# A change to a kernel

A Trainium2 kernel in raw Bass for eight cores. Each change is traced through the code before it is run; then its result is given, and at the end why.

## The inputs

From the reference program:

~~~python
D_MODEL = 1024
BATCH = 8
SEQ = 2048
DEPTH = 4
CHUNK = 64
Q_BLOCK = 128
EPS = 1e-6
NEG_INF = -1e30
FOX_HEADS = 8
FOX_HEAD_DIM = 64
FOX_WIDTH = FOX_HEADS * FOX_HEAD_DIM
CONV_WIDTH = D_MODEL - FOX_WIDTH
CONV_TAPS = 3
FOX_GATE_BIAS_MEAN = 2.0
AB_IN_COLS = 3 * FOX_WIDTH + FOX_HEADS + 3 * CONV_WIDTH
HGRN_HEADS = 8
HGRN_HEAD_DIM = D_MODEL // HGRN_HEADS
HGRN_WIDTH = HGRN_HEADS * HGRN_HEAD_DIM
C_IN_COLS = 4 * HGRN_WIDTH
FFN_HIDDEN = -(-8 * D_MODEL // (3 * 256)) * 256
N_AB_LAYERS = (DEPTH + 1) // 2
N_C_LAYERS = DEPTH // 2
kernel_name = "hybrid_fox_shortconv_hgrn2_trunk"
def setup_inputs(seed: int = 0) -> dict:
    key = jax.random.key(seed)
    ks = jax.random.split(key, 14)
    f32 = jnp.float32
    def w(k, shape, fan_in):
        return jax.random.normal(k, shape, f32) * (fan_in ** -0.5)
    def gain(k, shape):
        return 1.0 + 0.02 * jax.random.normal(k, shape, f32)
    return {
        "x": jax.random.normal(ks[0], (BATCH, SEQ, D_MODEL), f32),
        "norm_mix": gain(ks[1], (DEPTH, D_MODEL)),
        "norm_ffn": gain(ks[2], (DEPTH, D_MODEL)),
        "final_norm": gain(ks[3], (D_MODEL,)),
        "ab_w_in": w(ks[4], (N_AB_LAYERS, D_MODEL, AB_IN_COLS), D_MODEL),
        "fox_f_bias": FOX_GATE_BIAS_MEAN + 0.5 * jax.random.normal(ks[5], (N_AB_LAYERS, FOX_HEADS), f32),
        "conv_w": w(ks[6], (N_AB_LAYERS, CONV_TAPS, CONV_WIDTH), CONV_TAPS),
        "ab_w_out": w(ks[7], (N_AB_LAYERS, D_MODEL, D_MODEL), D_MODEL),
        "c_w_in": w(ks[8], (N_C_LAYERS, D_MODEL, C_IN_COLS), D_MODEL),
        "c_lower_bounds": 0.5 * jax.random.normal(ks[9], (N_C_LAYERS, HGRN_WIDTH), f32),
        "c_head_norm": gain(ks[10], (N_C_LAYERS, HGRN_WIDTH)),
        "c_w_out": w(ks[11], (N_C_LAYERS, HGRN_WIDTH, D_MODEL), HGRN_WIDTH),
        "ffn_w_in": w(ks[12], (DEPTH, D_MODEL, 2 * FFN_HIDDEN), D_MODEL),
        "ffn_w_out": w(ks[13], (DEPTH, FFN_HIDDEN, D_MODEL), FFN_HIDDEN),
    }
~~~

## The kernel

This version passes the check below. Parts that the changes do not touch are left out, as marked.

~~~python
import contextlib
import numpy as np
import concourse.bass as bass
import concourse.mybir as mybir
from concourse.bass_utils import run_bass_kernel_spmd
F32 = mybir.dt.float32
BF16 = mybir.dt.bfloat16
AF = mybir.ActivationFunctionType
ALU = mybir.AluOpType
S = 2048
D = 1024
NKC = 8
# ... lines 13 to 36 left out
K_ONES = 128
# ... lines 38 to 61 left out
        self.res = list(res)
class Tracker:
# ... lines 64 to 70 left out
    def _wait(self, eng, reads, writes):
# ... lines 72 to 77 left out
        for so, v in deps.items():
            if so is eng and eng.skip_self:
                continue
            if eng.waited.get(so, 0) >= v:
# ... lines 82 to 84 left out
    def op(self, eng, fn, reads=(), writes=()):
        if self.plan:
            return
        self._wait(eng, reads, writes)
        inst = fn()
        eng.cnt += 1
        inst.then_inc(eng.sem, 1)
        for r in reads:
            r.readers[eng] = eng.cnt
        for w in writes:
            w.writers[eng] = eng.cnt
    def dma(self, q, so, fn, reads=(), writes=()):
# ... lines 97 to 99 left out
        inst = fn()
# ... lines 101 to 106 left out
def flat_res(*items):
    out = []
    for it in items:
        if isinstance(it, Res):
            out.append(it)
        elif isinstance(it, Buf):
            out.extend(it.res)
        else:
            for x in it:
                out.extend(flat_res(x))
    return out
def build(layers, final, n_ab, n_c, n_ffn, comps=("mix", "ffn")):
    nc = bass.Bass("TRN2", target_bir_lowering=False)
    es = contextlib.ExitStack()
    T = Tracker()
# ... lines 122 to 140 left out
    with es:
        def sb(name, shape, dt):
            return es.enter_context(nc.sbuf_tensor(name, list(shape), dt))
# ... lines 144 to 150 left out
        hmid = sb("hmid", [128, 16], F32)
        gsc = sb("gsc", [128, 2, 3, 16], F32)
        ps = es.enter_context(nc.psum_tensor("ps", [128, 8, 512], F32))
        psf = ps[:, :, :].rearrange("p b c -> p (b c)")
        PE = Eng(nc, es, "pe", nc.tensor, skip_self=True)
        ACT = Eng(nc, es, "act", nc.scalar)
        DVE = Eng(nc, es, "dve", nc.vector)
# ... lines 158 to 173 left out
        bank = [Res(f"bank{i}") for i in range(8)]
        ring_res = [Res(f"ring{i}") for i in range(RING_BYTES // GRAN)]
        small_res = Res("small")
        deriv_res = Res("deriv")
        cst_res = Res("cst")
        hmid_res = Res("hmid")
# ... lines 180 to 192 left out
        onesb = cst[:, K_ONES:K_ONES + 128]
# ... lines 194 to 198 left out
        class WStream:
# ... lines 200 to 220 left out
            def _pump(self):
                while self.i_issue < len(self.plan):
                    key, src, a, b = self.plan[self.i_issue]
# ... lines 224 to 233 left out
                    dst = ring[:, off // 2:off // 2 + a * b]
                    res = ring_res[off // GRAN:(off + nb) // GRAN]
                    k = i % RING_SEMS
                    T.dma(POOL, ring_sems[k], lambda: nc.gpsimd.dma_start(out=dst, in_=src),
# ... lines 238 to 241 left out
            def get(self, key, src, a, b):
                if T.plan:
                    self.plan.append((key, src, a, b))
                    bf = Buf(ring[:, 0:a * b].rearrange("p (a b) -> p a b", a=a), [ring_res[0]])
                    bf.widx = -1
                    return bf
                i = self.i_get
                self.i_get += 1
                assert self.plan[i][0] == key, (self.plan[i][0], key)
                if i not in self.slots:
                    self._pump()
                return self.slots.pop(i)
# ... lines 254 to 263 left out
        def proj_fm(w, c0, m, banks):
            for kc in range(NKC):
                def fn():
                    inst = None
                    for tt in range(4):
                        inst = nc.tensor.matmul(ps[0:m, banks[tt], :], lhsT=w.ap[:, kc, c0:c0 + m],
                                                rhs=hT[:, kc, tt * 512:(tt + 1) * 512],
                                                start=(kc == 0), stop=(kc == NKC - 1))
                    return inst
                T.op(PE, fn, reads=flat_res(w, h_res[kc]), writes=[bank[b] for b in banks])
        def proj_tile(w, c0, m, b, t):
            def fn():
                inst = None
                for kc in range(NKC):
                    inst = nc.tensor.matmul(ps[0:m, b, :], lhsT=w.ap[:, kc, c0:c0 + m],
                                            rhs=hT[:, kc, t * 512:(t + 1) * 512],
                                            start=(kc == 0), stop=(kc == NKC - 1))
                return inst
            T.op(PE, fn, reads=flat_res(w, ht_res[t]), writes=[bank[b]])
        class Norm:
# ... lines 284 to 295 left out
            def ss(self, t, c):
# ... lines 297 to 304 left out
                if c == NKC - 1:
                    rs = self.rs[t % 2]
# ... lines 307 to 311 left out
            def apply(self, n=NKC):
                while self.todo and n:
                    n -= 1
                    t, c = self.todo.pop(0)
                    sl = slice(t * 512, (t + 1) * 512)
                    rs = self.rs[t % 2]
                    fin = self.gcol == C_GFIN
                    dst = xT if fin else hT
# ... lines 320 to 325 left out
            def store(self, t, c=0, n=NKC):
                sl = slice(t * 512, (t + 1) * 512)
# ... lines 328 to 330 left out
        class Ready:
            def __init__(self):
                self.left = []
            def need(self, t):
                while self.left and self.left[0][0] <= t:
                    self.left.pop(0)[1]()
            def hint(self):
                if len(self.left) == 1:
                    self.left.pop(0)[1]()
        def first_norm(gcol):
# ... lines 341 to 346 left out
            rd = Ready()
            rd.left = [(t, lambda t=t: tile(t)) for t in range(4)]
            return rd
        class OutProj:
# ... lines 351 to 355 left out
            def step(self, banks):
                t, dc = divmod(self.i, NKC)
                b = banks[self.nb % len(banks)]
                self.nb += 1
                w = self.w[dc // 2]
                cs = slice((dc % 2) * 128, (dc % 2) * 128 + 128)
                nk = self.nk
                parts = [(0, nk)] if dc else [(0, nk - 1), (nk - 1, nk)]
                for j0, j1 in parts:
                    rr = [self.rhs(j, t) for j in range(j0, j1)]
                    def fn():
                        inst = None
                        for j in range(j0, j1):
                            inst = nc.tensor.matmul(ps[:, b, :], lhsT=w.ap[:, j, cs], rhs=rr[j - j0].ap,
                                                    start=(j == 0), stop=(j == nk - 1))
                        return inst
                    T.op(PE, fn, reads=flat_res(w, rr), writes=[bank[b]])
                sl = slice(t * 512, (t + 1) * 512)
                T.op(DVE, lambda: nc.vector.tensor_tensor(out=xT[:, dc, sl], in0=xT[:, dc, sl], in1=ps[:, b, :], op=ALU.add),
                     reads=[bank[b], x_res[dc][t]], writes=[x_res[dc][t]])
                self.nm.square(t, dc)
                self.nm.apply(1)
                if self.i >= 2:
                    self.nm.ss(*divmod(self.i - 2, NKC))
                self.i += 1
            def run(self, banks):
                while self.i < 32:
                    self.step(banks)
                rd = Ready()
                def tail():
                    self.nm.apply()
                    self.nm.ss(3, 6)
                    self.nm.ss(3, 7)
                    self.nm.apply()
                rd.left = [(3, tail)]
                return rd
        def load_wout(units, src):
            out = []
            for dcp in range(4):
                bf = ubuf(units[dcp], 1, shape=("p (a b) -> p a b", dict(a=8)))
                dst = ubuf(units[dcp], 1)
                s_ = src(dcp)
                T.dma(POOL, sem_wo[dcp], lambda: nc.gpsimd.dma_start(out=dst.ap, in_=s_), writes=dst.res)
                out.append(bf)
            return out
        def ffn(gl, fi, rd, gnext):
# ... lines 402 to 405 left out
            for hc in range(NHC):
# ... lines 407 to 437 left out
                if hc == n0 - 1:
                    for dcp in range(4):
                        wo = W.get(("ffn_out", gl, dcp), ffn_out_d[fi, dcp][:, 0:n0 * 256], n0, 256)
                        for dcl in range(2):
                            dc = dcp * 2 + dcl
                            b0 = 4 * dcl
                            for j in range(n0):
                                a = ubuf(j, 1)
                                def fn():
                                    inst = None
                                    for tt in range(4):
                                        inst = nc.tensor.matmul(ps[:, b0 + tt, :], lhsT=wo.ap[:, j, dcl * 128:(dcl + 1) * 128],
                                                                rhs=a.ap[:, tt * 512:(tt + 1) * 512],
                                                                start=(j == 0), stop=(j == n0 - 1))
                                    return inst
# ... lines 453 to 459 left out
        def fox_layer(gl, ai, rd, gnext):
# ... lines 461 to 480 left out
            T.op(ACT, lambda: nc.scalar.activation(out=v4(F0.ap), in_=ps[0:8, 0:4, :], func=AF.Exp,
                                                   scale=-1.0, bias=nfb),
# ... lines 483 to 493 left out
            T.op(DVE, lambda: nc.vector.tensor_tensor(out=F1.ap, in0=F0.ap, in1=chl.ap[:, 1, :], op=ALU.subtract),
# ... lines 495 to 502 left out
            for j in range(4):
# ... lines 504 to 508 left out
                else:
                    wcx = W.get(("ab_conv_cx", gl, j), ab_cx_d[ai, j], NKC, 256)
# ... lines 511 to 515 left out
                T.op(DVE, lambda: nc.vector.tensor_tensor(out=v4(Zb.ap[:, 2:S + 2]), in0=v4(T0.ap),
                                                          in1=ps[:, b0:b0 + 4, :], op=ALU.mult),
                     reads=flat_res(T0, bank[b0:b0 + 4]), writes=Zb.res)
                wb = W.get(("ab_conv_b", gl, j), ab_cb_d[ai, j], NKC, 128)
# ... lines 520 to 522 left out
                T.op(DVE, lambda: nc.vector.tensor_scalar(out=Yb.ap, in0=Zb.ap[:, 0:S], scalar1=cw(0), scalar2=None,
                                                          op0=ALU.mult),
                     reads=flat_res(Zb, small_res), writes=Yb.res)
                T.op(DVE, lambda: nc.vector.scalar_tensor_tensor(out=Yb.ap, in0=Zb.ap[:, 1:S + 1], scalar=cw(1),
                                                                 in1=Yb.ap, op0=ALU.mult, op1=ALU.add),
                     reads=flat_res(Zb, Yb, small_res), writes=Yb.res)
                T.op(DVE, lambda: nc.vector.scalar_tensor_tensor(out=Yb.ap, in0=Zb.ap[:, 2:S + 2], scalar=cw(2),
                                                                 in1=Yb.ap, op0=ALU.mult, op1=ALU.add),
                     reads=flat_res(Zb, Yb, small_res), writes=Yb.res)
                T.op(DVE, lambda: nc.vector.tensor_tensor(out=v4(bout[j].ap), in0=v4(Yb.ap), in1=ps[:, a0:a0 + 4, :],
                                                          op=ALU.mult),
# ... lines 534 to 544 left out
            def pair_fillers(g):
                s2 = (g % 2) * 2
                watt = W.get(("ab_att", gl, g), ab_att_d[ai, g], NKC, 384)
                fl = []
                for which, c0, dst in ((0, 0, qaug), (1, 128, kaug)):
                    for half in range(2):
                        for kc in range(NKC):
                            def fn(kc=kc, half=half, c0=c0):
                                def mm():
                                    inst = None
                                    for t2 in range(2):
                                        tt = half * 2 + t2
                                        inst = nc.tensor.matmul(ps[:, 5 + t2, :], lhsT=watt.ap[:, kc, c0:c0 + 128],
                                                                rhs=hT[:, kc, tt * 512:(tt + 1) * 512],
                                                                start=(kc == 0), stop=(kc == NKC - 1))
                                    return inst
                                T.op(PE, mm, reads=flat_res(watt, h_res[kc]), writes=bank[5:7])
                            fl.append(fn)
                        for hh in range(2):
                            def fe(hh=hh, half=half, which=which, dst=dst):
                                o = dst[s2 + hh].ap[0:64, half * 1024:(half + 1) * 1024].rearrange("p (a b) -> p a b", a=2)
                                i_ = ps[hh * 64:hh * 64 + 64, 5:7, :]
                                if which == 0:
                                    T.op(DVE, lambda: nc.vector.tensor_scalar(out=o, in0=i_, scalar1=0.125, scalar2=None,
                                                                              op0=ALU.mult),
                                         reads=bank[5:7], writes=dst[s2 + hh].res)
                                else:
                                    T.op(DVE, lambda: nc.vector.tensor_copy(out=o, in_=i_),
                                         reads=bank[5:7], writes=dst[s2 + hh].res)
                            fl.append(fe)
                for qd in range(4):
                    for t4 in range(4):
                        def fv(qd=qd, t4=t4):
# ... lines 578 to 586 left out
                            T.op(PE, mm, reads=flat_res(watt, h_res), writes=[bank[7]])
                        fl.append(fv)
                    for hh in range(2):
# ... lines 590 to 594 left out
                        fl.append(fve)
                for hh in range(2):
# ... lines 597 to 604 left out
                    fl.append(fr)
                fl.append(lambda: W.release(watt))
                return fl
            steps = []
            for qt in range(4):
                for j in range(4 * qt + 4):
                    r = j - 4 * qt
                    steps.append((qt, j, 128 * r if r > 0 else 0, r >= 0))
            for f in pair_fillers(0):
                f()
            for g in range(4):
# ... lines 616 to 618 left out
                for hh in range(2):
# ... lines 620 to 622 left out
                    def emit_s(si):
                        qt, j, off, diag = steps[si]
                        sbk = sbanks[si % 3]
                        def fn():
                            inst = nc.tensor.matmul(ps[:, sbk, off:512], lhsT=kaug[i].ap[0:70, j * 128:(j + 1) * 128],
                                                    rhs=qaug[i].ap[0:70, qt * 512 + off:(qt + 1) * 512],
                                                    start=True, stop=(not diag))
                            if diag:
                                inst = nc.tensor.matmul(ps[:, sbk, off:off + 128], lhsT=ident, rhs=maskneg,
                                                        start=False, stop=True)
                            return inst
                        T.op(PE, fn, reads=flat_res(kaug[i], qaug[i], cst_res), writes=[bank[sbk]])
                    def emit_norm(qt):
                        ob = 3 + qt % 2
                        T.op(ACT, lambda: nc.scalar.activation(out=rb.ap, in_=ps[64:128, ob, :], func=AF.Ln),
                             reads=[bank[ob]], writes=rb.res)
                        T.op(ACT, lambda: nc.scalar.activation(out=rb.ap, in_=rb.ap, func=AF.Exp, scale=-1.0),
                             reads=rb.res, writes=rb.res)
                        T.op(DVE, lambda: nc.vector.tensor_tensor(
                            out=aout[h // 2].ap[(h % 2) * 64:(h % 2) * 64 + 64, qt * 512:(qt + 1) * 512],
                            in0=ps[0:64, ob, :], in1=rb.ap, op=ALU.mult),
                            reads=flat_res(bank[ob], rb), writes=aout[h // 2].res)
                    emit_s(0)
                    emit_s(1)
                    for si, (qt, j, off, diag) in enumerate(steps):
# ... lines 648 to 651 left out
                        ob = 3 + qt % 2
                        T.op(ACT, lambda: nc.scalar.activation(out=pt.ap[:, off:512], in_=ps[:, sbk, off:512],
                                                               func=AF.Exp),
# ... lines 655 to 657 left out
                        T.op(PE, lambda: nc.tensor.matmul(ps[:, ob, off:512], lhsT=vaug[i].ap[:, j, :],
                                                          rhs=pt.ap[:, off:512], start=(j == 0), stop=(j == 4 * qt + 3)),
                             reads=flat_res(pt, vaug[i]), writes=[bank[ob]])
# ... lines 661 to 663 left out
                        if j == 4 * qt + 3:
                            deferred.append((2, qt))
                    for _, q in deferred:
                        emit_norm(q)
                for f in fillers:
                    f()
            rhs = lambda j, t: abuf((17 + j if j < 4 else 9 + j) * 4096 + t * 1024, 1024)
            op = OutProj(wout, 8, rhs, gnext, [6, 7], 8)
            return op.run([0, 1, 2, 3, 4, 5])
        def hgrn_layer(gl, ci, rd, gnext):
            gj = gl // 2
# ... lines 675 to 682 stand in the diff
            AB, BB, CB = [abuf(o, 8 * KB, F32) for o in (AB0, BB0, CB0)]
            CB3 = CB.ap.rearrange("p (c t) -> p c t", t=128)
            QT = lambda h, q: quarter(QT0, (4 * h + q) % 6)
            G = lambda h, q: quarter(G0, (4 * h + q) % 6)
            KT = lambda q: quarter(KT0, q)
            VO = lambda h, q: quarter(VO0 + h * 4096, q)
            OT = [ubuf(h, 1) for h in range(8)]
            Wb = [abuf(W0 + i * 512, 512, F32) for i in range(4)]
            SB = [abuf(SB0 + i * 256, 256) for i in range(8)]
            b7bf = psf[:, 7 * 512:7 * 512 + 256].bitcast(BF16)
            pend = []
            nbank = [0]
            def pump(fl):
                if fl:
                    mm, evac = fl.pop(0)
                    b = nbank[0] % 3
                    nbank[0] += 1
                    mm(b)
                    pend.append((evac, b))
                    if len(pend) > 1:
                        e, eb = pend.pop(0)
                        e(eb)
            def flush():
                while pend:
                    e, eb = pend.pop(0)
                    e(eb)
            def proj_items(key, src, h, evac):
                w = W.get((key, gl, h), src, NKC, 128)
                fl = []
                for q in range(4):
                    def mm(b, q=q):
                        def fn():
                            inst = None
                            for kc in range(NKC):
                                inst = nc.tensor.matmul(ps[:, b, :], lhsT=w.ap[:, kc, :],
                                                        rhs=hT[:, kc, q * 512:(q + 1) * 512],
                                                        start=(kc == 0), stop=(kc == NKC - 1))
                            return inst
                        T.op(PE, fn, reads=flat_res(w, h_res), writes=[bank[b]])
                        if q == 3:
                            W.release(w)
                    fl.append((mm, lambda b, q=q: evac(b, q)))
                return fl
            def f_items(h):
                def evac(b, q):
                    dst = quarter(AB0, q, 1, F32)
                    T.op(ACT, lambda: nc.scalar.activation(out=dst.ap, in_=ps[:, b, :], func=AF.Sigmoid),
                         reads=[bank[b]], writes=dst.res)
                return proj_items("c_f", c_f_d[ci, h], h, evac)
            def g_items(h):
                def evac(b, q):
                    dst = G(h, q)
                    T.op(ACT, lambda: nc.scalar.activation(out=dst.ap, in_=ps[:, b, :], func=AF.Silu),
                         reads=[bank[b]], writes=dst.res)
                return proj_items("c_g", c_g_d[ci, h], h, evac)
            def q_items(h):
                noml = deriv[:, DV_NOML + gj * 8 + h:DV_NOML + gj * 8 + h + 1]
                def evac(b, q):
                    dst = QT(h, q)
                    e = quarter(BB0, q, 1, F32)
                    T.op(DVE, lambda: nc.vector.scalar_tensor_tensor(out=dst.ap, in0=ps[:, b, :], scalar=noml,
                                                                     in1=e.ap, op0=ALU.mult, op1=ALU.mult),
                         reads=flat_res(bank[b], e, deriv_res), writes=dst.res)
                return proj_items("c_q", c_q_d[ci, h], h, evac)
            def v_items(pair, part, parts):
                n = 8 // parts
                w = W.get(("c_v", gl, pair, part), c_v_d[ci, pair], NKC, 256)
                fl = []
                for i in range(n):
                    t2 = part * n + i
                    def mm(b, t2=t2, i=i):
                        def fn():
                            inst = None
                            for k in range(2):
                                o = ps[:, b, :].rearrange("p (a k e) -> p a k e", a=2, k=2)[:, :, k, :]
                                tt = 2 * t2 + k
                                for kc in range(NKC):
                                    inst = nc.tensor.matmul(o, lhsT=hT[:, kc, tt * 128:(tt + 1) * 128],
                                                            rhs=w.ap[:, kc, :].rearrange("p (a e) -> p a e", a=2),
                                                            start=(kc == 0), stop=(kc == NKC - 1))
                            return inst
                        T.op(PE, fn, reads=flat_res(w, h_res), writes=[bank[b]])
                        if i == n - 1:
                            W.release(w)
                    def evac(b, t2=t2):
                        o = Uf[:, 2 * pair * 2048:(2 * pair + 2) * 2048].rearrange("p (a x) -> p a x", a=2)[
                            :, :, t2 * 256:(t2 + 1) * 256]
                        res = [r for a in range(2) for r in abuf((2 * pair + a) * 4096 + t2 * 512, 512).res]
                        T.op(ACT, lambda: nc.scalar.copy(out=o, in_=ps[:, b, :].rearrange("p (a x) -> p a x", a=2)),
# ... lines 772 to 782 stand in the diff
                init = 0.0 if half == 0 else CB.ap[:, 1023:1024]
# ... lines 784 to 811 stand in the diff
                                                                 op0=ALU.add, op1=ALU.mult),
# ... lines 813 to 819 stand in the diff
                    in1=gsc[:, h % 2, 0, 4 * q:4 * q + n].rearrange("p (c o) -> p c o", o=1).broadcast_to([128, n, 128]),
# ... lines 821 to 827 stand in the diff
                    for i in range(n):
                        inst = nc.tensor.transpose(b7bf[:, i * 128:(i + 1) * 128], ke.ap[:, i * 128:(i + 1) * 128], ident)
                    return inst
                T.op(PE, fnt, reads=flat_res(ke, cst_res), writes=[bank[7]])
                def fna():
                    inst = None
                    for i in range(4):
                        c0 = i * 128
                        nc.tensor.matmul(ps[0:64, 5, c0:c0 + 128], lhsT=kt.ap[:, c0:c0 + 64],
                                         rhs=qt.ap[:, c0:c0 + 128], start=True, stop=True)
                        inst = nc.tensor.matmul(ps[64:128, 5, c0 + 64:c0 + 128], lhsT=kt.ap[:, c0 + 64:c0 + 128],
# ... lines 839 to 845 stand in the diff
                T.op(DVE, lambda: nc.vector.tensor_tensor(
                    out=v4(dm.ap), in0=v4(ps[:, 5, :]),
# ... lines 848 to 854 stand in the diff
                    for i in range(n):
                        inst = nc.tensor.matmul(ps[:, 6, i * 128:(i + 1) * 128], lhsT=kd.ap[:, i * 128:(i + 1) * 128],
                                                rhs=v.ap[:, i * 128:(i + 1) * 128], start=True, stop=True)
                    return inst
                T.op(PE, fn, reads=flat_res(kd, v), writes=[bank[6]])
                for i in range(n):
                    c = 4 * q + i
                    u = ps[:, 6, i * 128:(i + 1) * 128]
                    sn, sp = Wb[c % 4], Wb[(c - 1) % 4]
                    gr = gsc_res[h % 2]
                    if c == 0:
                        T.op(DVE, lambda: nc.vector.tensor_copy(out=sn.ap, in_=u), reads=[bank[6]], writes=sn.res)
                    else:
                        b12 = gsc[:, h % 2, 2, c - 1:c]
                        T.op(DVE, lambda: nc.vector.scalar_tensor_tensor(out=sn.ap, in0=sp.ap, scalar=b12, in1=u,
                                                                         op0=ALU.mult, op1=ALU.add),
                             reads=flat_res(sp, gr, bank[6]), writes=sn.res)
                    b1 = gsc[:, h % 2, 1, c:c + 1]
                    sbn = SB[(c + 1) % 8]
                    T.op(ACT, lambda: nc.scalar.activation(out=sbn.ap, in_=sn.ap, func=AF.Copy, scale=b1),
# ... lines 875 to 1027 stand in the diff
            T.dma(SP, sem_misc, lambda: nc.sync.dma_start(out=small[:, :], in_=small_d[:, :]), writes=[small_res])
            T.dma(POOL, sem_cst, lambda: nc.gpsimd.dma_start(out=cst[:, :], in_=const_d[:, :]), writes=[cst_res])
            for t in range(4):
                for k in range(2):
                    T.dma(SP, sem_xc[2 * t + k], lambda: nc.sync.dma_start(
                        out=xT[:, 4 * k:4 * k + 4, t * 512:(t + 1) * 512],
                        in_=xT_d[k * 512:(k + 1) * 512, t * 512:(t + 1) * 512].rearrange("(a p) s -> p a s", p=128)),
                        writes=[x_res[c][t] for c in range(4 * k, 4 * k + 4)])
            T.op(DVE, lambda: nc.vector.memset(deriv[:, :], 0.0), writes=[deriv_res])
            T.op(DVE, lambda: nc.vector.memset(deriv[:, NDERIV - 1:NDERIV], EPS), writes=[deriv_res])
            T.op(DVE, lambda: nc.vector.memset(deriv[:, NDERIV - 2:NDERIV - 1], 1.0), writes=[deriv_res])
            T.op(DVE, lambda: nc.vector.tensor_tensor(out=deriv[:, DV_LB + 8:DV_LB + 16], in0=small[:, C_CLB + 8:C_CLB + 16],
                                                      in1=small[:, C_CLB:C_CLB + 8], op=ALU.subtract),
                 reads=[small_res, deriv_res], writes=[deriv_res])
            T.op(ACT, lambda: nc.scalar.activation(out=deriv[:, DV_LB + 8:DV_LB + 16], in_=deriv[:, DV_LB + 8:DV_LB + 16],
                                                   func=AF.Sigmoid),
                 reads=[deriv_res], writes=[deriv_res])
            T.op(DVE, lambda: nc.vector.tensor_scalar(out=deriv[:, DV_OML:DV_OML + 16], in0=deriv[:, DV_LB:DV_LB + 16],
                                                      scalar1=-1.0, scalar2=1.0, op0=ALU.mult, op1=ALU.add),
                 reads=[deriv_res], writes=[deriv_res])
            T.op(DVE, lambda: nc.vector.tensor_scalar(out=deriv[:, DV_NOML:DV_NOML + 16], in0=deriv[:, DV_LB:DV_LB + 16],
                                                      scalar1=1.0, scalar2=-1.0, op0=ALU.mult, op1=ALU.add),
                 reads=[deriv_res], writes=[deriv_res])
            T.op(DVE, lambda: nc.vector.tensor_scalar(out=deriv[:, DV_NFB:DV_NFB + 2], in0=small[:, C_FBIAS:C_FBIAS + 2],
                                                      scalar1=-1.0, scalar2=None, op0=ALU.mult),
                 reads=[small_res, deriv_res], writes=[deriv_res])
        def body():
            stages = []
            for (gl, mi, fi) in layers:
                if "mix" in comps:
                    stages.append((hgrn_layer if gl % 2 else fox_layer, gl, mi, C_GMIX + gl * 8))
                if "ffn" in comps:
                    stages.append((ffn, gl, fi, C_GFFN + gl * 8))
            gnext = [s[3] for s in stages[1:]] + [C_GFIN if final else None]
            rd = first_norm(stages[0][3])
            for (fn, gl, i, _), gn in zip(stages, gnext):
                rd = fn(gl, i, rd, gn)
            rd.need(3)
            if not T.plan:
                nc.sync.wait_ge(sem_out.sem, sem_out.cnt)
        T.plan = True
        body()
        T.plan = False
# ... lines 1071 to 1074 left out
def _consts():
# ... lines 1076 to 1083 left out
    c[:, K_SCAN:K_SCAN + 1024] = np.broadcast_to((tt % 128) != 64, (128, 1024))
# ... lines 1085 to 1122 left out
def run_layers(xT_list, inp, wts, layer_ids, final, comps=("mix", "ffn")):
# ... lines 1124 to 1128 left out
    for i, l in enumerate(layer_ids):
        if l % 2 == 0:
            layers.append((l, ia, i)); ia += 1
        else:
            layers.append((l, ic, i)); ic += 1
# ... lines 1134 to 1148 left out
    res = run_bass_kernel_spmd(nc, in_maps, core_ids=list(range(NCORES)))
# ... lines 1150 to 1157 left out
~~~

## The check

Each version is built for the chip and then run in the instruction-level simulator with its race detector on. The run must end, and the outputs must be finite and agree with the reference within bounds. A version can fail by a data race, a semaphore race, a deadlock, NaN or inf, wrong values, a read of memory that it has not written, or a refusal by the build. The simulator fills memory that was never written with NaN and refuses most reads of bytes that still belong to an earlier tile.

## Change 1, to the kernel above

~~~diff
--- before.py
+++ after.py
@@ -675,8 +675,8 @@
             KB = 1024
             VO0, AB0, BB0, CB0 = 0, 32 * KB, 40 * KB, 48 * KB
             QT0, KT0, G0 = 56 * KB, 62 * KB, 66 * KB
-            KD0, DM0, W0, SB0 = 72 * KB, 74 * KB, 76 * KB, 78 * KB
-            O20, RS0, KE0 = 80 * KB, 82 * KB, 86 * KB
+            KD0, O20, DM0, W0, SB0 = 72 * KB, 73 * KB, 74 * KB, 76 * KB, 78 * KB
+            RS0, OG0, KE0 = 80 * KB, 82 * KB, 86 * KB
             def quarter(base, q, n=1, dt=BF16):
                 sz = 1024 if dt == BF16 else 2048
                 return abuf(base + q * sz, n * sz, dt)
@@ -772,11 +772,12 @@
                              reads=[bank[b]], writes=res)
                     fl.append((mm, evac))
                 return fl
-            def prep_ln(h):
+            def prep_ln(h, half):
                 lb = deriv[:, DV_LB + gj * 8 + h:DV_LB + gj * 8 + h + 1]
                 oml = deriv[:, DV_OML + gj * 8 + h:DV_OML + gj * 8 + h + 1]
-                T.op(ACT, lambda: nc.scalar.activation(out=BB.ap, in_=AB.ap, func=AF.Ln, scale=oml, bias=lb),
-                     reads=flat_res(AB, deriv_res), writes=BB.res)
+                src, dst = quarter(AB0, 2 * half, 2, F32), quarter(BB0, 2 * half, 2, F32)
+                T.op(ACT, lambda: nc.scalar.activation(out=dst.ap, in_=src.ap, func=AF.Ln, scale=oml, bias=lb),
+                     reads=flat_res(src, deriv_res), writes=dst.res)
             def prep_scan(half):
                 src = quarter(BB0, 2 * half, 2, F32)
                 dst = quarter(CB0, 2 * half, 2, F32)
@@ -784,28 +785,33 @@
                 T.op(DVE, lambda: nc.vector.tensor_tensor_scan(out=dst.ap, data0=scanmask, data1=src.ap, initial=init,
                                                                op0=ALU.mult, op1=ALU.add),
                      reads=flat_res(src, cst_res, [] if half == 0 else quarter(CB0, 1, 1, F32)), writes=dst.res)
-            def prep_mid(h):
+            def prep_mid(h, half):
                 hx = gsc[:, h % 2, :, :]
-                T.op(DVE, lambda: nc.vector.tensor_copy(out=hmid[:, :], in_=CB3[:, :, 63]), reads=CB.res,
+                cb = quarter(CB0, 2 * half, 2, F32)
+                cs = slice(8 * half, 8 * half + 8)
+                T.op(DVE, lambda: nc.vector.tensor_copy(out=hmid[:, cs], in_=CB3[:, cs, 63]), reads=cb.res,
                      writes=[hmid_res])
-                T.op(DVE, lambda: nc.vector.tensor_copy(out=hx[:, 0, :], in_=CB3[:, :, 127]), reads=CB.res,
+                T.op(DVE, lambda: nc.vector.tensor_copy(out=hx[:, 0, cs], in_=CB3[:, cs, 127]), reads=cb.res,
                      writes=[gsc_res[h % 2]])
+                T.op(DVE, lambda: nc.vector.tensor_tensor(
+                    out=CB3[:, cs, 0:64], in0=CB3[:, cs, 0:64],
+                    in1=hmid[:, cs].rearrange("p (c o) -> p c o", o=1).broadcast_to([128, 8, 64]), op=ALU.subtract),
+                    reads=flat_res(cb, hmid_res), writes=cb.res)
+            def prep_gsc(h):
+                hx = gsc[:, h % 2, :, :]
                 T.op(DVE, lambda: nc.vector.tensor_tensor(out=hx[:, 1, 0:15], in0=hmid[:, 1:16], in1=hx[:, 0, 0:15],
                                                           op=ALU.subtract),
                      reads=[hmid_res, gsc_res[h % 2]], writes=[gsc_res[h % 2]])
-                T.op(DVE, lambda: nc.vector.tensor_tensor(
-                    out=CB3[:, :, 0:64], in0=CB3[:, :, 0:64],
-                    in1=hmid[:, :].rearrange("p (c o) -> p c o", o=1).broadcast_to([128, 16, 64]), op=ALU.subtract),
-                    reads=flat_res(CB, hmid_res), writes=CB.res)
                 T.op(DVE, lambda: nc.vector.tensor_tensor(out=hx[:, 2, 0:15], in0=hx[:, 0, 1:16], in1=hx[:, 1, 0:15],
                                                           op=ALU.add),
                      reads=[gsc_res[h % 2]], writes=[gsc_res[h % 2]])
                 T.op(ACT, lambda: nc.scalar.activation(out=hx[:, :, 0:15], in_=hx[:, :, 0:15], func=AF.Exp),
                      reads=[gsc_res[h % 2]], writes=[gsc_res[h % 2]])
-            def prep_exp():
-                T.op(ACT, lambda: nc.scalar.activation(out=BB.ap, in_=CB.ap, func=AF.Exp), reads=CB.res, writes=BB.res)
-                T.op(ACT, lambda: nc.scalar.activation(out=CB.ap, in_=CB.ap, func=AF.Exp, scale=-1.0),
-                     reads=CB.res, writes=CB.res)
+            def prep_exp(half):
+                src, dst = quarter(CB0, 2 * half, 2, F32), quarter(BB0, 2 * half, 2, F32)
+                T.op(ACT, lambda: nc.scalar.activation(out=dst.ap, in_=src.ap, func=AF.Exp), reads=src.res, writes=dst.res)
+                T.op(ACT, lambda: nc.scalar.activation(out=src.ap, in_=src.ap, func=AF.Exp, scale=-1.0),
+                     reads=src.res, writes=src.res)
             def prep_k(q):
                 a, e, dst = quarter(AB0, q, 1, F32), quarter(CB0, q, 1, F32), KT(q)
                 T.op(DVE, lambda: nc.vector.scalar_tensor_tensor(out=dst.ap, in0=a.ap, scalar=-1.0, in1=e.ap,
@@ -813,7 +819,7 @@
                      reads=flat_res(a, e), writes=dst.res)
             def b_ke(h, q):
                 n = 4 if q < 3 else 3
-                kt, ke = KT(q), quarter(KE0, q % 2)
+                kt, ke = KT(q), quarter(KE0, 0)
                 T.op(DVE, lambda: nc.vector.tensor_tensor(
                     out=ke.ap[:, 0:n * 128].rearrange("p (a c) -> p a c", a=n),
                     in0=kt.ap[:, 0:n * 128].rearrange("p (a c) -> p a c", a=n),
@@ -821,7 +827,7 @@
                     op=ALU.mult),
                     reads=flat_res(kt, gsc_res[h % 2]), writes=ke.res)
             def b_ta(h, q):
-                kt, qt, ke = KT(q), QT(h, q), quarter(KE0, q % 2)
+                kt, qt, ke = KT(q), QT(h, q), quarter(KE0, 0)
                 n = 4 if q < 3 else 3
                 def fnt():
                     inst = None
@@ -839,7 +845,7 @@
                                                 rhs=qt.ap[:, c0 + 64:c0 + 128], start=True, stop=True)
                     return inst
                 T.op(PE, fna, reads=flat_res(kt, qt), writes=[bank[5]])
-                kd = quarter(KD0, q % 2)
+                kd = quarter(KD0, 0)
                 dm = quarter(DM0, q % 2)
                 T.op(DVE, lambda: nc.vector.tensor_copy(out=kd.ap[:, 0:n * 128], in_=b7bf[:, 0:n * 128]),
                      reads=[bank[7]], writes=kd.res)
@@ -848,7 +854,7 @@
                     in1=cmask.rearrange("p (o c) -> p o c", o=1).broadcast_to([128, 4, 128]), op=ALU.mult),
                     reads=flat_res(bank[5], cst_res), writes=dm.res)
             def b_u(h, q):
-                kd, v = quarter(KD0, q % 2), VO(h, q)
+                kd, v = quarter(KD0, 0), VO(h, q)
                 n = 4 if q < 3 else 3
                 def fn():
                     inst = None
@@ -875,153 +881,107 @@
                          reads=flat_res(sn, gr), writes=sbn.res)
             def b_pvi(h, q):
                 dm, v, qt = quarter(DM0, q % 2), VO(h, q), QT(h, q)
-                ob = 3 + q % 2
                 for i in range(4):
                     c = 4 * q + i
                     sl = slice(i * 128, (i + 1) * 128)
                     def fn():
-                        inst = nc.tensor.matmul(ps[:, ob, sl], lhsT=v.ap[:, sl], rhs=dm.ap[:, sl],
+                        inst = nc.tensor.matmul(ps[:, 3, sl], lhsT=v.ap[:, sl], rhs=dm.ap[:, sl],
                                                 start=True, stop=(c == 0))
                         if c > 0:
-                            inst = nc.tensor.matmul(ps[:, ob, sl], lhsT=SB[c % 8].ap, rhs=qt.ap[:, sl],
+                            inst = nc.tensor.matmul(ps[:, 3, sl], lhsT=SB[c % 8].ap, rhs=qt.ap[:, sl],
                                                     start=False, stop=True)
                         return inst
-                    T.op(PE, fn, reads=flat_res(dm, v, qt, SB[c % 8] if c > 0 else []), writes=[bank[ob]])
-                o2 = quarter(O20, q % 2)
-                T.op(ACT, lambda: nc.scalar.activation(out=o2.ap, in_=ps[:, ob, :], func=AF.Square),
-                     reads=[bank[ob]], writes=o2.res)
+                    T.op(PE, fn, reads=flat_res(dm, v, qt, SB[c % 8] if c > 0 else []), writes=[bank[3]])
+                o2, og, g = quarter(O20, 0), quarter(OG0, q % 2, 1, F32), G(h, q)
+                T.op(ACT, lambda: nc.scalar.activation(out=o2.ap, in_=ps[:, 3, :], func=AF.Square),
+                     reads=[bank[3]], writes=o2.res)
+                T.op(DVE, lambda: nc.vector.tensor_tensor(out=og.ap, in0=ps[:, 3, :], in1=g.ap, op=ALU.mult),
+                     reads=flat_res(bank[3], g), writes=og.res)
             def b_ss(h, q):
-                o2 = quarter(O20, q % 2)
-                T.op(PE, lambda: nc.tensor.matmul(ps[:, 7, :], lhsT=onesb, rhs=o2.ap, start=True, stop=True),
-                     reads=flat_res(o2, cst_res), writes=[bank[7]])
+                o2 = quarter(O20, 0)
+                T.op(PE, lambda: nc.tensor.matmul(ps[:, 4, :], lhsT=onesb, rhs=o2.ap, start=True, stop=True),
+                     reads=flat_res(o2, cst_res), writes=[bank[4]])
             def b_norm(h, q):
                 hn = small[:, C_HNORM + gj * 8 + h:C_HNORM + gj * 8 + h + 1]
-                rs, g, ot = quarter(RS0, q % 2, 1, F32), G(h, q), VO(h, q)
-                tb = rs
-                ob = 3 + q % 2
-                T.op(ACT, lambda: nc.scalar.activation(out=rs.ap, in_=ps[:, 7, :], func=AF.Ln, scale=1.0 / 128,
+                rs, og, ot = quarter(RS0, 0, 1, F32), quarter(OG0, q % 2, 1, F32), VO(h, q)
+                T.op(ACT, lambda: nc.scalar.activation(out=rs.ap, in_=ps[:, 4, :], func=AF.Ln, scale=1.0 / 128,
                                                        bias=eps_ap),
-                     reads=flat_res(bank[7], deriv_res), writes=rs.res)
+                     reads=flat_res(bank[4], deriv_res), writes=rs.res)
                 T.op(ACT, lambda: nc.scalar.activation(out=rs.ap, in_=rs.ap, func=AF.Exp, scale=-0.5),
                      reads=rs.res, writes=rs.res)
-                T.op(DVE, lambda: nc.vector.scalar_tensor_tensor(out=tb.ap, in0=ps[:, ob, :], scalar=hn, in1=rs.ap,
+                T.op(DVE, lambda: nc.vector.scalar_tensor_tensor(out=ot.ap, in0=og.ap, scalar=hn, in1=rs.ap,
                                                                  op0=ALU.mult, op1=ALU.mult),
-                     reads=flat_res(bank[ob], rs, small_res), writes=tb.res)
-                T.op(DVE, lambda: nc.vector.tensor_tensor(out=ot.ap, in0=tb.ap, in1=g.ap, op=ALU.mult),
-                     reads=flat_res(tb, g), writes=ot.res)
-            def fill(fl):
+                     reads=flat_res(og, rs, small_res), writes=ot.res)
+            T.op(DVE, lambda: nc.vector.memset(ps[64:128, 5, :], 0.0), writes=[bank[5]])
+            at = {}
+            def put(P, fn, *args):
+                at.setdefault(P, []).append((fn, args))
+            for n in range(8):
+                P0 = 16 * n
+                d = 4 if n == 0 else 0
+                if n > 1:
+                    put(P0 + 8, b_norm, n - 2, 3)
+                put(P0 + 8 - d, prep_ln, n, 0)
+                put(P0 + 8 - d, prep_ln, n, 1)
+                put(P0 + 9 - d, prep_scan, 0)
+                put(P0 + 10 - d, prep_scan, 1)
+                put(P0 + 10 - d, prep_mid, n, 0)
+                put(P0 + 11 - d, prep_exp, 0)
+                put(P0 + 12 - d, prep_mid, n, 1)
+                put(P0 + 12 - d, prep_exp, 1)
+                put(P0 + 13 - d, prep_gsc, n)
+                for q in range(4):
+                    put(P0 + 13 + q, prep_k, q)
+            for n in range(8):
+                P0 = 16 * n
+                for q in range(4):
+                    put(P0 + 16 + 4 * q, b_ke, n, q)
+                    put(P0 + 17 + 4 * q, b_ta, n, q)
+                    put(P0 + 19 + 4 * q, b_u, n, q)
+                    put(P0 + 22 + 4 * q, b_pvi, n, q)
+                    late = 1 if q == 0 and n > 0 else 0
+                    put(P0 + 24 + 4 * q + late, b_ss, n, q)
+                    if q < 3 or n > 5:
+                        put(P0 + 24 + 4 * q + late, b_norm, n, q)
+            def slot(P, fl):
                 if fl:
                     pump(fl)
-                elif op is not None:
-                    op.step([0, 1])
+                for fn, args in at.get(P, []):
+                    fn(*args)
+            f, g, v = f_items(0), g_items(0), v_items(0, 0, 1)
+            for k, fl in enumerate((f, f, f, g, g, g, f, g)):
+                if k < 3:
+                    rd.need(k)
+                if k == 6:
+                    rd.need(3)
+                slot(k - 4, fl)
+                if k == 0:
+                    rd.hint()
+            for k in range(8):
+                slot(4 + k, v)
+            fl = q_items(0)
+            for k in range(4):
+                slot(12 + k, fl)
+            for n in range(1, 8):
+                for k, src in enumerate((f_items, g_items, None, q_items)):
+                    if src is not None:
+                        fl = src(n)
+                    elif n < 7:
+                        fl = v_items((n + 1) // 2, (n + 1) % 2, 2)
+                    else:
+                        fl = []
+                    for i in range(4):
+                        slot(16 * n + 4 * k + i, fl)
+            flush()
             op = None
-            T.op(DVE, lambda: nc.vector.memset(ps[64:128, 5, :], 0.0), writes=[bank[5]])
-            fl = f_items(0)
-            fv = v_items(0, 0, 1)
-            rd.need(0)
-            pump(fl)
-            rd.hint()
-            rd.need(1)
-            pump(fl)
-            rd.need(2)
-            pump(fl)
-            for _ in range(4):
-                pump(fv)
-            rd.need(3)
-            pump(fl)
-            pump(fv)
-            prep_ln(0)
-            prep_scan(0)
-            prep_scan(1)
-            prep_mid(0)
-            for _ in range(3):
-                pump(fv)
-            prep_exp()
-            fl = q_items(0) + g_items(0)
-            for i in range(8):
-                pump(fl)
-                if i < 4:
-                    prep_k(i)
-            for h in range(8):
-                nxt = h + 1 if h < 7 else None
-                fl = f_items(nxt) if nxt else []
-                if not nxt:
+            for P in range(128, 149):
+                if P == 129:
                     op = OutProj(load_wout([8, 9, 10, 11], lambda dcp: c_out_d[ci, dcp]), 8,
                                  lambda j, t: VO(j, t), gnext, [2], 12)
-                if h > 0:
-                    b_pvi(h - 1, 3)
-                b_ke(h, 0)
-                b_ta(h, 0)
-                b_ke(h, 1)
-                pump(fl)
-                pump(fl)
-                b_u(h, 0)
-                pump(fl)
-                pump(fl)
-                b_pvi(h, 0)
-                if h < 6:
-                    fl = v_items(1 + h // 2, h % 2, 2)
-                if h > 0:
-                    b_ss(h - 1, 3)
-                pump(fl)
-                if h == 6 or h == 7:
-                    flush()
-                if nxt:
-                    prep_ln(nxt)
-                    prep_scan(0)
-                if h > 0:
-                    b_norm(h - 1, 3)
-                b_ta(h, 1)
-                b_ke(h, 2)
-                b_ss(h, 0)
-                pump(fl)
-                b_norm(h, 0)
-                b_u(h, 1)
-                if nxt:
-                    prep_scan(1)
-                fill(fl)
-                if nxt:
-                    prep_mid(nxt)
-                fill(fl)
-                if nxt:
-                    flush()
-                    prep_exp()
-                    fl = q_items(nxt)
-                b_pvi(h, 1)
-                fill(fl)
-                b_ta(h, 2)
-                b_ke(h, 3)
-                b_ss(h, 1)
-                fill(fl)
-                b_u(h, 2)
-                if nxt:
-                    prep_k(0)
-                b_norm(h, 1)
-                fill(fl)
-                if nxt:
-                    prep_k(1)
-                fill(fl)
-                b_pvi(h, 2)
-                if nxt:
-                    fl = g_items(nxt)
-                b_ta(h, 3)
-                if nxt:
-                    prep_k(2)
-                b_ss(h, 2)
-                b_norm(h, 2)
-                fill(fl)
-                b_u(h, 3)
-                if nxt:
-                    prep_k(3)
-                fill(fl)
-                fill(fl)
-                fill(fl)
-                if not nxt:
-                    b_pvi(h, 3)
-                    b_ss(h, 3)
-                    b_norm(h, 3)
-            flush()
-            return op.run([0, 1, 3, 4, 5, 6])
+                if P > 136:
+                    op.step([0, 1])
+                slot(P, [])
+            return op.run([0, 1, 5, 6, 7])
         eps_ap = deriv[:, NDERIV - 1:NDERIV]
         one_ap = deriv[:, NDERIV - 2:NDERIV - 1]
         def setup():
~~~

### Trace

1. The diff, hunk by hunk.
 - Offsets: KD0 (72 KB), O20 (73) and KE0 (86) shrink to one 1 KB quarter each. RS0 (80) is one 2 KB quarter, and OG0 (82) is two float32 quarters.
 - `prep_ln`, `prep_mid` and `prep_exp` take a half. `prep_gsc` is split off. AB, BB, CB, `hmid` and `gsc` are touched.
 - `b_ke`, `b_ta` and `b_u` use KE and KD quarter 0.
 - `b_pvi` uses bank 3 only, writes O2 and now also OG from `G(h, q)`. `b_ss` uses bank 4. `b_norm` reads bank 4 and OG.
 - The hand-written order becomes a table `at` keyed by slot P. `slot` pumps first, then runs the table's entries.
 - The tail runs P = 128..148 with `op.step` for P > 136, then `op.run([0, 1, 5, 6, 7])`.

2. Layout. KD 72-73, O2 73-74, DM 74-76, Wb 4*512 bytes = 76-78, SB 8*256 = 78-80, RS 80-82, OG 82-86, KE 86-87. G spans six quarters, 66-72. No two buffers overlap.

3. Ordering mechanism. `T.op` records readers and writers per `Res`, so accesses are ordered in the order in which the Python code emits them. A read of the wrong version therefore shows up as a value fault, not a race. The new OG operands follow this: `reads=flat_res(bank[3], g), writes=og.res`, VectorE with one PSUM input and one SBUF input, which is legal. The half-wise `prep_mid` and `prep_exp` name `cb.res`, `src.res` and `dst.res` over the same halves they access.

4. Start-up. Slots k-4 run -4..3 with f,f,f,g,g,g,f,g. `pump` delays each evacuation by one pump, so f q3 (k = 6) is evacuated at k = 7, slot 3. `prep_ln(0, ...)` is at 0+8-4 = 4, after it. For n = 1, f is pumped at 16..19 and q3 is evacuated at 20; `prep_ln` is at 24. This holds.

5. Does `prep_mid(n, 0)` disturb the second scan? At P0+10 the scan of half 1 is listed first, and its `init` is column 1023, which is outside `0:64` of its block. `prep_gsc` at P0+13 follows both mids (10, 12), so `hmid[:, 1:16]` is complete. This closes.

6. KT and AB. `prep_k(3)` of head n is at 16n+16 and reads AB q3. The next f's q3 is evacuated at 16n+20. KT(0) is rewritten at 16n+29 and last read by `b_ta` at 16n+17; KT(3) is rewritten at 16n+32 and read at 16n+29. Both are in order.

7. Single buffers. KE is written at 16+4q and read at 17+4q. KD is written at 17+4q and read at 19+4q, before 21+4q. O2 is written at 22+4q and read at 24+4q, or 25 with `late`, before 26. Bank 4 for (n, 3) is written at 16n+36 and read by `b_norm(n, 3)` at 16n+40 for n = 0 to 5, and at 16n+36 for n = 6 and 7. The next head's first `b_ss` is at 16n+41. OG slot 1 of (n, 3) is written at 34 and read at 40 (at 36 for n = 6 and 7), before (n+1, 1) writes at 42. All hold.

8. QT, six slots, `(4 * h + q) % 6`. q of head n+1 is pumped at 16n+28..31 and evacuated at 29..32. QT(n+1, 2) reuses QT(n, 0) at 31, last read at 22. QT(n+1, 3) reuses QT(n, 1) at 32, last read at 26. This closes.

9. G, six slots, same formula. Its last reader moved into `b_pvi`, at P0+22+4q. Is a quarter still live when the next head's g lands?
 - For n = 1, `g_items` takes k = 1, so slots 16+4+i = 20..23, with evacuations at slots 21, 22, 23, 24. Slot 24 does pump, because `v_items(1, 0, 2)` is a full list.
 - G(1, 0): index 4, not used by head 0 (indices 0..3). G(1, 1): index 5, free.
 - G(1, 2): index 6 % 6 = 0, reuses G(0, 0). It is written at 23; G(0, 0) is read at 22. Safe.
 - G(1, 3): index 7 % 6 = 1, reuses G(0, 1). It is written at slot 24. G(0, 1) is read by `b_pvi(0, 1)` at 0+22+4 = 26.
 The write comes first. `b_pvi(0, 1)` multiplies head 0's second quarter by head 1's fourth-quarter gate.

10. Middle and last trips. G(4, 3): index 19 % 6 = 1, evacuated at 64+8 = 72. G(3, 1): index 13 % 6 = 1, read at 48+26 = 74. Clobbered again. G(7, 3): index 31 % 6 = 1, evacuated at 120. G(6, 1): index 25 % 6 = 1, read at 96+26 = 122. Clobbered. Heads 0..6 all get a foreign gate on tokens 512..1023. The tracker waits for the overwrite as the latest writer, so the data is finite, ordered and wrong.

11. V tiles. `v_items((n+1)//2, (n+1)%2, 2)` at n = 1 gives heads 2 and 3, quarters 0 and 1, slots 24..27; n = 2 gives quarters 2 and 3. `b_u(2, 0)` at 51 comes after both. Fine.

12. Tail. `op.step` precedes `slot(P, [])`. At P = 137 step 0 has t = 0, dc = 0 and reads VO(j, 0) for j 0..7. `b_norm(7, 0)`, which writes VO(7, 0), sits at 112+24+1 = 137 because `late` is 1, so it is emitted after that step. Step 0 multiplies head 7's raw v instead of its output. Step 8 at 145 needs VO(7, 1), written at 140, which is fine. This is a second finite error, in one 128 x 512 block. `load_wout` at 129 overwrites AB and BB, last read at 128.

13. PSUM and build. Banks 0-2 are for the pump, 3 for output, 4 for sums, 5 for A, 6 for U and 7 for transposes. `op.step([0, 1])` with norm bank 2 follows `flush()`. `op.run([0, 1, 5, 6, 7])` stays off bank 2. `WStream`'s ring handling is left out; at most f, g and v are open together, and nothing printed shows it to block.

14. Weighing. Both faults are certain on every schedule, since both are emission order. The gate overwrite hits seven of eight heads over a quarter of the tokens in each hgrn layer, far above rounding. The VO(7, 0) read adds to it. Neither makes NaN, a race or a hang. The forecast is finite outputs that disagree with the reference.

Verdict before the run: it gives wrong values (chance of passing: 3 in 100).

### Result

The version failed with a data race.

~~~text
PsumBankConflict: PSUM bank conflict (core 0): Activation READ(ps) and the earlier DVE READ(ps) both use PSUM bank 3, partitions 0-31, and nothing orders them: the earlier instruction is DVE instruction #366 and engine Activation is only synchronized with DVE instructions through #363.
Prior Instruction I-8004 : DVE TensorTensor out=[dt.float32@U_set+20992:[[22528, 128], [1, 512]]] in=[dt.float32@ps_set+1536:[[4096, 128], [1, 512]], dt.bfloat16@U_set+33792:[[45056, 128], [1, 512]]] op=AluOpType.mult  update:S[s_dve]++1
Current Instruction I-8002 : ACT Activation out=[dt.bfloat16@U_set+37376:[[45056, 128], [1, 512]]] in=[dt.float32@ps_set+1536:[[4096, 128], [1, 512]], 0, 1, 0] func=ActivationFunctionType.Square  update:S[s_act]++1
~~~

## Trying a fix

DVE's `og` multiply (I-8004, #366) and Activation's `Square` (I-8002) in `b_pvi` read PSUM bank 3. Activation had waited only through DVE #363. `T.op` orders a write against earlier accesses but gives two readers no order, so step 3's reasoning from named operands misses this collision. The change set it off by adding the second, immediate reader; formerly DVE read behind `rs`, which followed `Square`. Declaring `bank[3]` in `Square`'s `writes` makes DVE wait for it, and the next `Square` wait for DVE. Other printed banks have one reader or a data chain.

Steps 9 and 12 hold: G(1, 3) is overwritten at 24 before the read at 26, and VO(7, 0) is read before its norm at 137. Seven gate slots, `KD0` in the freed KE kilobyte and steps after 137 cure these.

~~~diff
--- before.py
+++ after.py
@@ -676,5 +676,5 @@
             VO0, AB0, BB0, CB0 = 0, 32 * KB, 40 * KB, 48 * KB
             QT0, KT0, G0 = 56 * KB, 62 * KB, 66 * KB
-            KD0, O20, DM0, W0, SB0 = 72 * KB, 73 * KB, 74 * KB, 76 * KB, 78 * KB
+            KD0, O20, DM0, W0, SB0 = 87 * KB, 73 * KB, 74 * KB, 76 * KB, 78 * KB
             RS0, OG0, KE0 = 80 * KB, 82 * KB, 86 * KB
             def quarter(base, q, n=1, dt=BF16):
@@ -684,5 +684,5 @@
             CB3 = CB.ap.rearrange("p (c t) -> p c t", t=128)
             QT = lambda h, q: quarter(QT0, (4 * h + q) % 6)
-            G = lambda h, q: quarter(G0, (4 * h + q) % 6)
+            G = lambda h, q: quarter(G0, (4 * h + q) % 7)
             KT = lambda q: quarter(KT0, q)
             VO = lambda h, q: quarter(VO0 + h * 4096, q)
@@ -895,5 +895,5 @@
                 o2, og, g = quarter(O20, 0), quarter(OG0, q % 2, 1, F32), G(h, q)
                 T.op(ACT, lambda: nc.scalar.activation(out=o2.ap, in_=ps[:, 3, :], func=AF.Square),
-                     reads=[bank[3]], writes=o2.res)
+                     reads=[bank[3]], writes=flat_res(o2, bank[3]))
                 T.op(DVE, lambda: nc.vector.tensor_tensor(out=og.ap, in0=ps[:, 3, :], in1=g.ap, op=ALU.mult),
                      reads=flat_res(bank[3], g), writes=og.res)
@@ -979,5 +979,5 @@
                     op = OutProj(load_wout([8, 9, 10, 11], lambda dcp: c_out_d[ci, dcp]), 8,
                                  lambda j, t: VO(j, t), gnext, [2], 12)
-                if P > 136:
+                if P > 137:
                     op.step([0, 1])
                 slot(P, [])
~~~

`Square` now counts as a writer of bank 3, so DVE's read follows it and the next output matmul follows both; no cycle arises. Seven gate quarters fill 66-73 KB and KD takes 87-88, within the 45056 two-byte elements that the message shows. G(n+1, 3) then reuses G(n, 0), read at 22 and rewritten at 24. The first projection step comes at 138, after the norm at 137. Left-out norm buffers and weight-ring code are the remaining risk, a modest one. Chance of passing: 86 in 100.

The patched version passed the check.

The run confirms that the patched version passes the check; it was not run on a chip. The write declared for `Square` is a real wait, so it cures the fault; it gives up only the overlap of two reads that may not overlap. Adding `o2` to the multiply's reads would have served as well. The hunks for G, `KD0` and `P > 137` were never run alone, so the run does not prove each one.

## Why change 1 failed

The deciding rule is on the PSUM page of the Trainium skill: two engines may not use one bank and quadrant at once, reads against reads included. A chip would be harmed if the reads overlap: that page measured a ScalarE read with a VectorE read raising `PSUM_COLLISION`, the readers mostly getting wrong data. Before the change, `in1=rs.ap` protected the lines: `rs` came from sums that PE had made of `o2`, so `Square` had finished.

The trace in hindsight. Step 3 failed at "so accesses are ordered in the order in which the Python code emits them". It assumed that emission order orders every pair, and then checked that one PSUM input is legal. Step 13 listed bank 3 "for output" without its two reading engines. Step 14's "Neither makes NaN, a race or a hang" covers only the two faults it had found, yet it went on to forecast finite outputs as if no third fault remained. Comparing the two declared lists in `b_pvi` would have shown it.

The recount upholds steps 9 and 12. Step 10 is right for G(4, 3) but fails at "G(7, 3): index 31 % 6 = 1, evacuated at 120". For n = 7 the list in slots 120 to 123 is empty, and `slot` pumps only `if fl:`, so that evacuation waits for the first `q_items` pump at 124, after the read of G(6, 1) at 122. The overwrite therefore hits heads 0 to 5, not "Heads 0..6", and step 14's "seven of eight heads" should be six. The wrong values of the gate overwrite and of the early projection step were never seen in a run, because the race stopped the check. The patched version has neither fault: with `% 7`, G(n, 3) is written at 16n+8 for n = 1 to 6 and at 124 for n = 7, after the last read of G(n-1, 0), which held that quarter, at 16n+6, and `if P > 137:` starts after the norm.

To carry over. When a change adds a second engine's read of a PSUM bank, check that the two reads are ordered through some written resource, because a dependency tracker that leaves read pairs free does not prevent the bank collision that the PSUM page describes.
